# A change to a kernel

A Trainium2 kernel in raw Bass. Each change is traced through the code before it is run; then its result is given, and at the end why.

## The inputs

From the reference program:

~~~python
D_MODEL = 1024
BATCH = 1
SEQ = 1024
DEPTH = 1
GLA_HEADS = 4
GLA_DK = 64
GLA_DV = 128
GLA_QK_WIDTH = GLA_HEADS * GLA_DK
GLA_WIDTH = GLA_HEADS * GLA_DV
GATE_RANK = 16
GATE_NORMALIZER = 16.0
CHUNK = 64
CONV_WIDTH = D_MODEL // 2
CONV_GROUPS = 8
CONV_K = 3
MIX_WIDTH = GLA_WIDTH + CONV_WIDTH
D_FF = int(math.ceil(8 * D_MODEL / 3 / 256) * 256)
NORM_EPS = 1e-6
COL_Q = GLA_QK_WIDTH
COL_K = GLA_QK_WIDTH
COL_V = GLA_WIDTH
COL_G = GLA_WIDTH
COL_A = GATE_RANK
COL_CB = CONV_WIDTH
COL_CC = CONV_WIDTH
COL_CH = CONV_WIDTH
IN_COLS = COL_Q + COL_K + COL_V + COL_G + COL_A + COL_CB + COL_CC + COL_CH
CHUNK_2 = 128
A_WIDTH = D_MODEL
A_GROUPS = 8
A_GROUP_DIM = A_WIDTH // A_GROUPS
N_HEADS = 16
HEAD_DIM = 64
B_WIDTH = N_HEADS * HEAD_DIM
DILATED_PATTERNS = ((128, 1), (512, 4), (2048, 16))
BLOCK = 128
N_BRANCHES = 2
EPS = 1e-6
NEG_INF = -1e30
IN_COLS_2 = 3 * A_WIDTH + 4 * B_WIDTH + N_BRANCHES * D_MODEL
_drawn_inputs = setup_inputs
def setup_inputs(seed=0):
    out = dict(first_inputs(seed))
    for name, value in second_inputs(seed + 1).items():
        if name != "x":
            out[name + "_2"] = value
    return out
def setup_inputs(seed=0):
    import zlib
    import numpy as np
    out = dict(_drawn_inputs(seed))
    spreads = {}
    factors = {'b_gate': 8.0,
     'gla_norm_g': 6.447,
     'norm2_g': 4.673,
     'norm_f_g': 2.711,
     'b_s_2': 8.289,
     'g_v_2': 24.472}
    for name, (base, spread) in spreads.items():
        noise = np.random.default_rng([zlib.crc32(name.encode()), seed]).standard_normal(out[name].shape)
        drawn = base * np.exp(spread * noise) if base else spread * noise
        out[name] = __import__('jax').numpy.asarray(drawn.astype(out[name].dtype))
    for name, factor in factors.items():
        out[name] = (out[name] * factor).astype(out[name].dtype)
    return out
~~~

## The kernel

This version passes the check below. Parts that the changes do not touch are left out, as marked.

~~~python
import concourse.bass as bass
from concourse import mybir
from contextlib import ExitStack
import numpy as np
P = 128
D = 1024
S = 1024
KT = D // P
HALF = 512
EPS = 1e-6
GLA_HEADS, DK, DV, CHUNK, RANK = 4, 64, 128, 64, 16
NCH = S // CHUNK
NBLK = S // P
# ... lines 14 to 80 left out
class Pair:
# ... lines 82 to 89 left out
    def index(self, per=1, k=0):
        return self.count(per, k)
# ... lines 92 to 116 left out
def steps(text, before=True, done=True, head=True, first=True):
# ... lines 118 to 126 left out
AT_O = (13, 15, 18, 20)
# ... lines 128 to 133 left out
def two_blocks(nc, xT, weights, vecs, gate_up, mix_w, mix_b, dist, logm, ident, out):
# ... lines 135 to 138 left out
    with ctx:
        at = {}
        top = (nc.sbuf_base + 63) // 64 * 64
        def place(name, cols, dt=f32, offset=None, rows=P):
            nonlocal top
            shape = [rows] + (list(cols) if isinstance(cols, (list, tuple)) else [cols])
            size = 4 * int(np.prod(shape[1:]))
            if offset is None:
                offset, top = top, top + (size + 63) // 64 * 64
            at[name] = offset
            return nc.alloc_sbuf_tensor_at(name, shape, dt, offset=offset)
        XH = place("x_hi", [KT, S], f32r)
        XL = place("x_lo", [KT, S], f32r)
        WK = place("work", [20, S])
        XR = place("residual", [KT, S])
        wk, xr = at["work"], at["residual"]
# ... lines 155 to 158 left out
        IDN = place("identity", P)
        ONES = place("ones", P)
        R = place("rstd", S)
        RT = place("rstd_tokens", [4, NBLK])
# ... lines 163 to 169 stand in the diff
        ML = place("m_lo", [8, S], f32r, wk + 8 * 4 * S)
        VS = [place(f"gla_v_states{h}", [NCH, DV], f32, (xr, wk + U_V * 4096)[h // 2] + h % 2 * 8192)
              for h in range(GLA_HEADS)]
        KS = place("gla_k_s", [2, S], f32, xr + 4 * 4096)
# ... lines 174 to 180 stand in the diff
        VT = place("att_v", S, f32, xr + 8192)
        QS = place("att_q_split", S, f32r, xr + 12288)
        KH = place("att_k_hi", S, f32r, xr + 16384)
        KL = place("att_k_lo", S, f32r, xr + 20480)
        VHL = place("att_v_split", [2, NBLK, P], f32r, xr + 24576)
        DIST = place("distances", S, f32, wk)
        LOGM = place("log_counts", S, f32, wk + 4096)
        PB0 = place("att_p_early", [4, HALF], f32, wk + 2 * 4096)
# ... lines 189 to 201 left out
        WS = place("w_sums", [4, 4, P], f32, wk + 14 * 4096)
        GATE = WK[:, 16]
        UB = place("p1_p6", HALF, f32, wk + 19 * 4096)
        XSUM = place("x_sum", [4, HALF], f32, wk + 18 * 4096)
        B7, B5, B1, B6 = 2, 3, 0, 1
        ONE, TWO = WK[:, 16], WK[:, 17]
        VTOK, AVSUM = WK[:, 18], WK[:, 18]
        MIXES = place("mix_slices", [2, 2, P], f32, wk + 19 * 4096 + 2048)
# ... lines 210 to 215 stand in the diff
        def psum(name, shape):
            return ctx.enter_context(nc.psum_tensor(name, shape, f32))
        PD = psum("dense", [P, 2, S])
        PA = psum("aux", [P, 4, HALF])
# ... lines 220 to 227 left out
        def sem(name):
            return ctx.enter_context(nc.semaphore(name))
        x_in = [sem(f"x_in{k}") for k in range(KT)]
        vec_in, tab_in, gat_in = sem("vec_in"), sem("tab_in"), [sem("gat_in0"), sem("gat_in1")]
# ... lines 232 to 235 left out
        sq, acc, ss, rr, rt = sem("sq"), sem("acc"), sem("ss"), sem("rr"), sem("rt")
        dg, spr, rs = sem("diagonal"), sem("spread"), sem("rstd_there")
        a_there, last_half = sem("a_there"), sem("last_half")
# ... lines 239 to 241 left out
        s_t, m_t, mh, m_ready = sem("silu_done"), sem("m_t"), sem("mh"), sem("m_ready")
        z_mm, z_abs, z_add, ga, gd = sem("z_mm"), sem("z_abs"), sem("z_add"), sem("gla_act"), sem("gla_dve")
# ... lines 244 to 250 stand in the diff
        w_sel = sem("w_sel")
        sp_x, sp_mx, sp_t = sem("sp_x"), [sem(f"sp_mx{n}") for n in range(KT // 2)], [sem("sp_t0"), sem("sp_t1")]
# ... lines 253 to 276 left out
        SQ_NORM2, SQ_F, SQ_V, SQ_END = 8, 16, 32, 40
# ... lines 278 to 311 left out
        def bank(b):
# ... lines 313 to 327 left out
        def _(sp):
# ... lines 329 to 333 left out
            def loads(c, n):
                if n >= 2:
                    with sp.Fori(0, n // 2) as i:
                        load(Unit(c, i, 2))
                        load(Unit(c + 1, i, 2))
                if n % 2:
                    load(Unit(c + n - 1))
            for k in range(KT):
# ... lines 342 to 351 stand in the diff
                    loads(24, 2)
                if k >= 6:
                    sp.wait_ge(x_ready, 8 + k - 6 + 1)
                sp.dma_start(XR[:, k], xT[k]).then_inc(x_in[k], 16)
            loads(26, U_DUO - 26)
# ... lines 357 to 439 left out
            sp.dma_start(DIST[:], dist).then_inc(tab_in, 16)
            sp.dma_start(LOGM[:], logm).then_inc(tab_in, 16)
# ... lines 442 to 503 left out
            for t in range(2):
                tok = slice(t * HALF, (t + 1) * HALF)
                for k in range(KT):
                    if t and k in STORED_BY_ACT:
                        continue
                    if k in ENDED_BY_ACT:
                        sp.wait_ge(fin_act, len(ENDED_BY_ACT) * t + ENDED_BY_ACT.index(k) + 1)
                    else:
                        sp.wait_ge(fin, ENDED_BY_DVE.index(k) + len(ENDED_BY_DVE) * t + 1)
                    sp.dma_start(out[k][:, tok], XR[:, k, tok]).then_inc(outs, 16)
            sp.wait_ge(outs, 16 * 2 * KT)
        @block.gpsimd
        def _(pool):
# ... lines 517 to 529 left out
            pool.memset(ONES[:], 1.0).then_inc(consts, 1)
            for u in range(2, U_OUT + 2):
                split(Unit(u))
                if u == 3:
                    pool.wait_ge(rs, 1)
                    pool.memset(RESET, 1.0).then_inc(g_const, 1)
                    pool.wait_ge(g_const, 1)
                    pool.memset(RESET.rearrange("p (c t) -> p c t", t=CHUNK)[:, :, 0:1], 0.0).then_inc(g_const, 1)
# ... lines 538 to 548 left out
            def lo_half(p, i):
# ... lines 550 to 552 left out
                pool.tensor_tensor(WL[:, h // 2, at4], quarter(p, i), WH[:, h // 2, at4].bitcast(f32),
                                   ALU.subtract).then_inc(*((d_lo, 1) if i < 6 else (w_lo, 2)))
# ... lines 555 to 592 left out
        def _(pe):
            def unit(u, H=XH, L=XL, nk=KT, ready=None, between=None, half=None, banks=None):
# ... lines 595 to 601 left out
                for g, (t, k) in enumerate(order):
# ... lines 603 to 608 left out
                    tok = slice(t * HALF, (t + 1) * HALF)
                    hi, lo = (H[k][:, tok], L[k][:, tok]) if isinstance(H, list) else (H[:, k, tok], L[:, k, tok])
# ... lines 611 to 626 left out
            def token_sums(count, src, bank=0, blocks=range(NBLK)):
                pe.wait_ge(acc, count)
                for b in blocks:
# ... lines 630 to 640 stand in the diff
            pe.wait_ge(consts, 1)
            for _ in range(WARM):
                pe.matmul(PA[:, 3, 0:P], ONES[:], ONES[:], start=True, stop=True)
            def rank_part(k):
# ... lines 645 to 647 left out
                for t in range(2):
                    tok = slice(t * HALF, (t + 1) * HALF)
# ... lines 650 to 654 left out
            def q_part(k):
# ... lines 656 to 658 left out
                for t in range(2):
                    tok = slice(t * HALF, (t + 1) * HALF)
                    dst = PD[:, 1, tok]
                    pe.matmul(dst, WH[:, 1, k], XH[:, k, tok], start=(k == 0), stop=False)
                    pe.matmul(dst, WH[:, 1, k], XL[:, k, tok], start=False, stop=False)
                    last = pe.matmul(dst, WL[:, 1, k], XH[:, k, tok], start=False, stop=(k == KT - 1))
                if k == KT - 1:
                    last.then_inc(mm_done, 1)
            for k in range(KT + LAG):
                if k < KT:
                    rank_part(k)
# ... lines 670 to 681 stand in the diff
                    src = KS[:, n // 2]
                    pe.wait_ge(gd, 11 + 2 * (n // 2))
# ... lines 684 to 705 left out
            def scores(j):
# ... lines 707 to 709 left out
                else:
                    pe.wait_ge(sc_cp, 2)
                    pe.wait_ge(o_rd, 2)
                for b in range(NBLK):
                    tok = slice(b * P, (b + 1) * P)
                    for p in range(2):
                        rows = slice(p * DK, (p + 1) * DK)
# ... lines 717 to 719 left out
            def outputs(h):
                pe.wait_ge(q_put, h + 1)
                pe.wait_ge(sc_cp, 2 * (h // 2) + 2)
                if h:
                    pe.wait_ge(o_rd, h)
                for c in range(NCH):
                    last = pe.matmul(PA[:, 2 + c // 8, c % 8 * CHUNK:(c % 8 + 1) * CHUNK], VS[h][:, c],
                                     SC[:, h % 2, c // 2, c % 2 * CHUNK:(c % 2 + 1) * CHUNK],
# ... lines 728 to 739 stand in the diff
                    gate_logits()
                for n in AT_TURN.get(u, ()):
                    turn(n)
                if u in AT_KV:
                    chunk_products(AT_KV.index(u))
                if u in AT_NORM:
                    norm_sums(AT_NORM.index(u))
                if u in AT_SCORES:
                    scores(AT_SCORES.index(u))
                if u in AT_O:
                    outputs(AT_O.index(u))
            unit(Unit(U_OUT), H=MIX_H, L=MIX_L, ready=(x_ready, 8))
# ... lines 752 to 758 stand in the diff
                pe.wait_ge(*product(p, i, d_hi, w_hi))
                pe.wait_ge(*product(p, i, d_lo, w_lo))
                h = half(p, i)
                for j in range(4):
                    wh, wl = WH[:, h // 2, 4 * (h % 2) + j], WL[:, h // 2, 4 * (h % 2) + j]
                    pe.matmul(bank(b), wh, hi[:, j], start=(first and j == 0), stop=False, skip_group_check=True)
                    pe.matmul(bank(b), wh, lo[:, j], start=False, stop=False, skip_group_check=True)
                    last = pe.matmul(bank(b), wl, hi[:, j], start=False, stop=(j == 3), skip_group_check=True)
# ... lines 767 to 811 left out
            for n, tiles in enumerate(DOWN_TILES):
                of = [kept(8 * n + k) for k in range(tiles)]
                his, los = [h for h, _ in of], [x for _, x in of]
                unit(Unit(U_DOWN + 8 * n), H=his, L=los, nk=tiles, ready=(m_ready, 8 * n),
                     banks=None if n else ([(joined, 4 * DUOS)], [(evac, U_DOWN)]))
                for m in range(1, 8):
# ... lines 818 to 824 stand in the diff
                pe.wait_ge(avn, g + 1)
                if g:
                    pe.wait_ge(v_tc, 2 * g)
                for b in range(NBLK):
                    last = pe.transpose(PA[:, b // 4, b % 4 * P:(b % 4 + 1) * P],
                                        XR[:, g, b * P:(b + 1) * P], IDN[:])
                    if b % 4 == 3:
                        last.then_inc(v_tp, 1)
            def mixing(g):
# ... lines 834 to 837 left out
                for b in range(NBLK):
                    last = pe.matmul(PA[:, 2 + b // 4, b % 4 * P:(b % 4 + 1) * P],
                                     VTOK[:, b * P:(b + 1) * P], MIXES[:, g % 2, 0],
                                     start=True, stop=True)
                last.then_inc(mix_mm, 1)
# ... lines 843 to 849 stand in the diff
            def v_transposes(pair, q):
                if q == 0:
                    pe.wait_ge(v_in, pair.count(16, 16))
                for b in range(4):
                    last = pe.transpose(PA[:, q, b * P:(b + 1) * P],
                                        VT[:, (4 * q + b) * P:(4 * q + b + 1) * P], IDN[:])
                last.then_inc(vt_tp, 1)
            def score_chunk(pair, m, n):
                i, c, w = chunks_of(m)[n]
                base, sb = steps_before(m), m % 2
                bank = 0 if sb and n % 2 else 2
# ... lines 861 to 873 left out
            def turn_p(pair, m, k):
                base, sb = steps_before(m), m % 2
                bank = k % 2 if sb else 1
# ... lines 877 to 886 left out
            def weigh_v(pair, m, k):
# ... lines 888 to 891 left out
                lo = max(0, k - 4 * sb) * P
# ... lines 893 to 922 left out
            def last_sums(t, of):
                pe.wait_ge(*((acc, SQ_END + KT - 1) if of == 0 else (sq, SQ_END + KT + t)))
# ... lines 925 to 929 left out
            def last_spread(t):
                pe.wait_ge(dg, 6 + t)
# ... lines 932 to 944 left out
        def _(act):
            def split(u):
# ... lines 947 to 951 left out
                act.copy(WH[:, u.slot], WR[:, u.slot]).then_inc(w_hi, 1)
# ... lines 953 to 959 left out
            def square(src, n, scale=1.0):
                if n >= 2:
                    act.wait_ge(acc, n - 1)
                act.activation(WK[:, TMP + n % 2], src, ACT.Square, scale=scale).then_inc(sq, 1)
            def root(n, cols=slice(0, NBLK)):
                act.wait_ge(rr, n)
                act.activation(RT[:, n % 4, cols], RT[:, n % 4, cols], ACT.Sqrt).then_inc(rt, 1)
            def rstd(n, dst=R[:], bank=0):
                act.wait_ge(spr, n)
                act.copy(dst, one(PA[:, bank:bank + 2])).then_inc(rs, 1)
# ... lines 970 to 972 left out
            for k in range(KT):
                act.wait_ge(x_in[k], 16)
                act.activation(XH[:, k], XR[:, k], ACT.Copy, scale=vec(V_G1 + k)).then_inc(xh, 1)
                if k == 0:
                    act.wait_ge(w_raw[0], 16)
                    act.copy(WH[:, 0, :, 0:RANK], WR[:, 0, :, 0:RANK]).then_inc(w_hi, 1)
                if k == 1:
                    act.wait_ge(w_raw[1], 16)
                    act.copy(WH[:, 1], WR[:, 1]).then_inc(w_hi, 1)
# ... lines 982 to 984 left out
            root(1)
            for u in range(1, U_OUT):
# ... lines 987 to 992 stand in the diff
                        act.activation(ZE[j], one(PA[:, 2 * j:2 * j + 2]), ACT.Abs, bias=vec(V_BG + j)
                                       ).then_inc(z_abs, 1)
# ... lines 995 to 1010 left out
                for n in AT_TURN.get(u, ()):
# ... lines 1012 to 1015 left out
                    if i < 2:
                        act.copy(KTOK[:, blocks, i * P:(i + 1) * P], src).then_inc(g_tc, 1)
                    else:
                        of = VS[i - 2][:].rearrange("p (b e) d -> p e b d", e=2)
                        act.copy(of[rows_v(0), 0, blocks], src[rows_v(0)])
                        act.copy(of[rows_v(1), 1, blocks], src[rows_v(1)]).then_inc(g_tc, 1)
# ... lines 1022 to 1025 left out
                if u in AT_SCORES:
                    for h in (2 * AT_SCORES.index(u), 2 * AT_SCORES.index(u) + 1):
# ... lines 1028 to 1031 left out
                        for e in range(2):
                            last = act.copy(SC[rows_s(e), h % 2, :, rows_v(e)], q[:, e])
                        last.then_inc(q_put, 1)
                if u in AT_O:
                    h = AT_O.index(u)
                    act.wait_ge(o_mm, h + 1)
                    act.copy(MIXED[h], one(PA[:, 2:4])).then_inc(o_cp, 1)
# ... lines 1039 to 1045 stand in the diff
                    act.activation(GT, GT, ACT.Sqrt).then_inc(o_rs, 1)
                for k in AT_SPLIT.get(u, ()):
# ... lines 1048 to 1051 left out
                    act.copy(MIX_H[k], MIXED[k]).then_inc(xh, 1)
            def hi_part(k, src, scale=None):
                if scale is None:
                    act.copy(XH[:, k], src).then_inc(xh, 1)
# ... lines 1056 to 1073 left out
            def hi_sum(n, src, sums=0):
                act.wait_ge(t_sum, sums + n + 1)
                act.copy(TX[:, n, 0], src).then_inc(t_hi, 1)
            def hi_again(e, t, p=0):
                act.wait_ge(mm_done, units_before(p))
                act.wait_ge(t_sum, 4 if p < DUOS else 8)
                tok = slice(t * HALF, (t + 1) * HALF)
                act.copy(XHV[:, e, :, tok], XV[:, e, :, tok]).then_inc(b_hi, 1)
            def hi_half(p, i):
# ... lines 1083 to 1086 left out
                if i in (0, 1, 3, 6):
                    act.wait_ge(w_sum, 4 * p + (0, 1, 3, 6).index(i) + 1)
# ... lines 1089 to 1093 left out
            def keep_p1(p):
                act.wait_ge(prod, 6 * p + 3)
                act.wait_ge(evac, units_before(p))
                act.copy(UB[:], bank(B1)).then_inc(p1_kept, 1)
            def silu_left(p):
                act.wait_ge(prod, 6 * p + 5)
                act.wait_ge(m_t, T_DUO + p)
                act.activation(GATE[:, 0:HALF], bank(B1), ACT.Silu).then_inc(p12, 1)
# ... lines 1102 to 1104 left out
            def m_hi(t):
# ... lines 1106 to 1117 left out
                act.copy(kept(t)[0], WK[:, 12 + t % 2]).then_inc(mh, 1)
# ... lines 1119 to 1165 left out
            act.copy(WH[:, u.slot], WR[:, u.slot]).then_inc(w_hi, 1)
# ... lines 1167 to 1325 left out
            def p_hi(pair, m, k):
                base, sb = steps_before(m), m % 2
                lo = max(0, k - 4 * sb) * P
                bank = k % 2 if sb else 1
# ... lines 1330 to 1333 left out
            def o_part(pair, m):
                act.wait_ge(pv, pair.count(24, steps_before(m) + 4 + 4 * (m % 2)))
                act.copy(OT[0:DH], PA[DH:P, 3]).then_inc(o_half, 1)
# ... lines 1337 to 1343 left out
            def store(pair, m):
                if m == 0:
                    act.wait_ge(ya_up, pair.count(1, 1))
                    act.dma_start(d_ya[pair.index()], MXL[:]).then_inc(sp_ya, 16)
                elif m >= 2:
                    act.wait_ge(g_act, pair.count(4, m + 1))
                    act.dma_start((d_ga, d_gb)[m - 2][pair.index()], GAB[:, m - 2]).then_inc(sp_t[m - 2], 16)
            def store_y(pair):
                act.wait_ge(yb_up, pair.count(1, 1))
                act.dma_start(d_yb[pair.index()], Y[:]).then_inc(sp_x, 16)
# ... lines 1354 to 1407 left out
            for k in range(KT):
# ... lines 1409 to 1416 left out
                act.activation(MH[:, k], WK[:, TMP + n % 2], ACT.Copy, scale=0.5).then_inc(mh, 1)
# ... lines 1418 to 1421 left out
            for k in range(KT):
# ... lines 1423 to 1426 left out
                if k < KT - 1:
                    act.wait_ge(evac, U_WO + k + 1)
                    act.activation(WK[:, 2 + n % 2], XR[:, k], ACT.Square).then_inc(sq, 1)
            act.preload_act_table(ACT.Sqrt)
            for t in range(2):
                tok = slice(t * HALF, (t + 1) * HALF)
                act.wait_ge(evac, U_WO + KT + t)
                act.activation(WK[:, 2 + n % 2, tok], XR[:, KT - 1, tok], ACT.Square).then_inc(sq, 1)
# ... lines 1435 to 1438 left out
                act.copy(R[:, tok], PA[:, 2]).then_inc(rs, 1)
            gains(1)
            for k in STORED_BY_ACT:
                if k in ENDED_BY_ACT:
                    act.wait_ge(fin_act, len(ENDED_BY_ACT) + ENDED_BY_ACT.index(k) + 1)
                else:
                    act.wait_ge(fin, len(ENDED_BY_DVE) + ENDED_BY_DVE.index(k) + 1)
                act.dma_start(out[k][:, HALF:S], XR[:, k, HALF:S]).then_inc(outs, 16)
        @block.vector
        def _(dve):
            def lo_part(k, src, n, scale=None, H=XH, L=XL, made=xh, ready=x_ready):
                dve.wait_ge(made, n)
                if scale is None:
                    dve.tensor_tensor(L[:, k], src, H[:, k].bitcast(f32), ALU.subtract).then_inc(ready, 1)
                else:
                    dve.scalar_tensor_tensor(L[:, k], src, scale, H[:, k].bitcast(f32),
                                             ALU.mult, ALU.subtract).then_inc(ready, 1)
# ... lines 1456 to 1463 left out
            def mean_recip(n, width=D, bank=0, cols=slice(0, NBLK)):
                dst = RT[:, n % 4, cols]
# ... lines 1466 to 1471 stand in the diff
                dve.tensor_tensor(dst[:, b0 * P:b1 * P].rearrange("p (b t) -> p b t", t=P),
                                  IDN[:].unsqueeze(1).to_broadcast([P, b1 - b0, P]),
                                  RT[:, n % 4, b0:b1].unsqueeze(2).to_broadcast([P, b1 - b0, P]),
                                  ALU.mult).then_inc(dg, 1)
            nonlocal_cv = [0]
            def chain(ins):
                nonlocal_cv[0] += 1
                ins.then_inc(cv, 1)
                dve.wait_ge(cv, nonlocal_cv[0])
# ... lines 1481 to 1485 left out
            dve.tensor_tensor(WH[:, 0, :, RANK:2 * RANK], WR[:, 0, :, 0:RANK], WH[:, 0, :, 0:RANK].bitcast(f32),
                              ALU.subtract).then_inc(w_lo, 1)
            for k in range(KT):
                lo_part(k, XR[:, k], k + 1, vec(V_G1 + k))
                if k == 1:
                    dve.wait_ge(w_hi, 2)
                    dve.tensor_tensor(WL[:, 1], WR[:, 1], WH[:, 1].bitcast(f32), ALU.subtract).then_inc(w_lo, 1)
            for k in range(KT):
                add_square(k, k == 0, WK[:, TMP + 2])
            def raw(u):
                dve.wait_ge(mm_done, u + 1)
                dve.tensor_copy(WK[:, u], PD[:, u]).then_inc(evac, 1)
            dve.wait_ge(mm_done, 1)
# ... lines 1499 to 1510 stand in the diff
                    E, Z, B = ZE[j], ZZ[j], ZB[j]
                    b3 = B.rearrange("p (c t) -> p c t", t=CHUNK)
                    e3 = E.rearrange("p (c t) -> p c t", t=CHUNK)
                    if stage == 1:
# ... lines 1515 to 1521 left out
                        dve.tensor_tensor(e3, b3[:, :, CHUNK - 1:CHUNK].to_broadcast([P, NCH, CHUNK]), b3,
                                          ALU.subtract).then_inc(gd, 1)
# ... lines 1524 to 1528 left out
            def gla_decays():
# ... lines 1530 to 1533 left out
                for j in range(2):
                    dve.wait_ge(ga, 3 + j)
                    dve.wait_ge(z_add, j + 1)
                    dve.scalar_tensor_tensor(ZZ[j], ZZ[j], 0.0, ZE[j], ALU.min, ALU.subtract).then_inc(gd, 1)
                dve.wait_ge(g_const, 2)
                for j in range(2):
                    dve.wait_ge(gd, 1 + j)
                    dve.tensor_tensor_scan(ZB[j], RESET, ZZ[j], 0.0, ALU.mult, ALU.add).then_inc(gd, 1)
# ... lines 1542 to 1554 left out
            def gla_scores(h):
# ... lines 1556 to 1560 left out
                for half in range(2):
                    rows = slice(half * CHUNK, (half + 1) * CHUNK)
                    last = dve.tensor_copy(SC[rows, h % 2, :, rows], ps[rows, :, rows])
                last.then_inc(sc_cp, 1)
            def gla_norm(h):
# ... lines 1566 to 1568 left out
                dve.tensor_scalar(GT, one(PA[:, 2:4]), 1.0 / DV, EPS, ALU.mult, ALU.add).then_inc(o_rd, 1)
            def gla_gate(h):
                O = MIXED[h]
                dve.wait_ge(o_rd, h + 1)
                dve.reciprocal(GT, GT).then_inc(o_rr, 1)
# ... lines 1574 to 1576 left out
                dve.scalar_tensor_tensor(O, O, vec(V_GN), GT, ALU.mult, ALU.mult).then_inc(g_out, 1)
            for u in range(U_OUT):
# ... lines 1579 to 1608 left out
                if u in AT_KV:
                    gla_states(AT_KV.index(u))
# ... lines 1611 to 1616 stand in the diff
                    gla_gate(AT_NORM.index(u - 1))
                for k in AT_SPLIT.get(u, ()):
                    dve.wait_ge(xh, 8 + k + 1)
                    dve.tensor_tensor(MIX_L[k], MIXED[k], MIX_H[k].bitcast(f32), ALU.subtract
# ... lines 1621 to 1624 left out
            for k in range(KT):
                dve.wait_ge(x_in[k], 32)
                add_to_residual(Unit(U_OUT + k), k)
# ... lines 1628 to 1634 stand in the diff
            def gated_tile(t):
                dve.wait_ge(evac, U_GU + 2 * t + 2)
                dve.wait_ge(s_t, t + 1)
                dve.tensor_tensor(m_buffer(t), GATE, m_buffer(t), ALU.mult).then_inc(m_t, 1)
            def lo_sum(n, src, sums=0):
                dve.wait_ge(t_hi, sums + n + 1)
                dve.tensor_tensor(TX[:, n, 1], src, TX[:, n, 0].bitcast(f32), ALU.subtract).then_inc(t_lo, 1)
            def lo_again(n, e, t):
                dve.wait_ge(b_hi, n + 1)
                tok = slice(t * HALF, (t + 1) * HALF)
                dve.tensor_tensor(XLV[:, e, :, tok], XV[:, e, :, tok], XHV[:, e, :, tok].bitcast(f32),
                                  ALU.subtract).then_inc(b_lo, 1)
            def weight_sums(p):
# ... lines 1648 to 1652 left out
                dve.tensor_tensor(WS[:, 0], a11, a21, ALU.subtract).then_inc(w_sum, 1)
                dve.tensor_tensor(WS[:, 1], a21, a22, ALU.add).then_inc(w_sum, 1)
                dve.wait_ge(w_sum, 4 * p + 2)
                dve.tensor_tensor(WS[:, 2], WS[:, 1], a11, ALU.subtract).then_inc(w_sum, 1)
# ... lines 1657 to 1659 left out
                dve.tensor_tensor(WS[:, 3], a12, WS[:, 2], ALU.subtract).then_inc(w_sum, 1)
            def m_lo(t):
                dve.wait_ge(mh, t + 1)
                hi, lo = kept(t)
                dve.tensor_tensor(lo, WK[:, 12 + t % 2], hi.bitcast(f32), ALU.subtract).then_inc(m_ready, 1)
# ... lines 1665 to 1674 left out
            dve.tensor_tensor(XSUM[:], b22, b12, ALU.subtract).then_inc(t_sum, 1)
            dve.wait_ge(t_sum, 1)
            dve.tensor_tensor(b12, b12, b11, ALU.subtract).then_inc(t_sum, 1)
# ... lines 1678 to 1681 left out
            dve.tensor_tensor(XSUM[:], b22, b12, ALU.subtract).then_inc(t_sum, 1)
# ... lines 1683 to 1688 left out
            dve.tensor_tensor(b12, b21, XSUM[:], ALU.subtract).then_inc(t_sum, 1)
# ... lines 1690 to 1700 left out
            for p in range(DUOS):
# ... lines 1702 to 1708 left out
                dve.tensor_tensor(UB[:], UB[:], bank(B6), ALU.add).then_inc(joined, 1)
# ... lines 1710 to 1712 left out
                dve.tensor_tensor(up[:, right], UB[:], bank(B7), ALU.add).then_inc(joined, 1)
                dve.wait_ge(joined, 4 * p + 2)
                dve.tensor_tensor(up[:, right], up[:, right], bank(B5), ALU.add).then_inc(joined, 1)
# ... lines 1716 to 1721 left out
                dve.tensor_tensor(up[:, left], UB[:], bank(B7), ALU.add).then_inc(joined, 1)
                dve.wait_ge(mm_done, U_DUO + 2 * p + 2)
                dve.tensor_tensor(GATE[:, right], UB[:], bank(B5), ALU.add).then_inc(evac, 2)
# ... lines 1725 to 1733 left out
            for n in range(3):
                for k in range(KT):
# ... lines 1736 to 1740 left out
                    if n == 2:
                        lo_part(k, XR[:, k], 24 + k + 1, GG[:, k:k + 1])
                        for t in range(2):
# ... lines 1744 to 1746 left out
                            if k == 0:
                                dve.tensor_copy(dst, WK[:, TMP + t]).then_inc(acc, 1)
                            else:
                                dve.wait_ge(acc, m - 1)
                                dve.tensor_tensor(dst, dst, WK[:, TMP + t], ALU.add).then_inc(acc, 1)
            mean_recip(3)
            V, U = RT[:, 0], RT[:, 3]
            dve.wait_ge(ss, 4)
            dve.wait_ge(rr, 3)
            chain(dve.scalar_tensor_tensor(V, PA[:, 2, 0:NBLK], 1.0 / D, U, ALU.mult, ALU.mult))
            chain(dve.tensor_scalar(V, V, EPS, None, ALU.add))
# ... lines 1758 to 1765 stand in the diff
                                         LOGM[:], ALU.mult, ALU.add).then_inc(bias, 1)
            def head_q(pair, h):
                dve.wait_ge(q_hi, pair.count(2, h + 1))
                dve.scalar_tensor_tensor(QS[DH:P], Q2[DH:P], DH ** -0.5, QS[DH:P].bitcast(f32),
                                         ALU.mult, ALU.subtract).then_inc(q_lo, 1)
            def head_k(pair, h):
                dve.wait_ge(k_hi, pair.count(2, h + 1))
                dve.tensor_tensor(KL[:], K2[:], KH[:].bitcast(f32), ALU.subtract).then_inc(k_lo, 1)
# ... lines 1774 to 1777 left out
            def gated_pair(q):
                k = au_tile(q)
                for n, (t, of) in enumerate(((k + 1, TWO), (k, ONE))):
# ... lines 1781 to 1784 left out
                    dve.tensor_tensor(XR[:, t], XR[:, t], of, ALU.mult).then_inc(mx_upd, 1)
# ... lines 1786 to 1792 left out
            dve.tensor_tensor(XSUM[:], b22, b12, ALU.subtract).then_inc(t_sum, 1)
            dve.wait_ge(t_sum, 5)
            dve.wait_ge(sp_right, 16)
            dve.tensor_tensor(b12, b12, b11, ALU.subtract).then_inc(t_sum, 1)
# ... lines 1797 to 1800 left out
            dve.tensor_tensor(XSUM[:], b22, b12, ALU.subtract).then_inc(t_sum, 1)
# ... lines 1802 to 1805 left out
            dve.tensor_tensor(b12, b21, XSUM[:], ALU.subtract).then_inc(t_sum, 1)
# ... lines 1807 to 1814 left out
            for q in range(V_DUOS):
                p, g = DUOS + q, group(q)
                if is_av(q - 1):
                    for k in (av_tile(q - 1), av_tile(q - 1) + 1):
                        add_square(SQ_V + k, k == 0, AVSUM)
                if is_au(q - 1):
                    gated_pair(q - 1)
                if g is not None:
                    if g == 0:
                        dve.wait_ge(rs, 5)
                    dve.scalar_tensor_tensor(XR[:, g], XR[:, g], vec(V_GV + g), R[:], ALU.mult, ALU.mult
# ... lines 1826 to 1832 stand in the diff
                dve.wait_ge(sp_t[1], puts(q))
                dve.wait_ge(joined, 4 * p + 1)
                dve.tensor_tensor(TWO[:, right], UB[:], bank(B7), ALU.add).then_inc(joined, 1)
                dve.wait_ge(joined, 4 * p + 2)
                dve.tensor_tensor(TWO[:, right], TWO[:, right], bank(B5), ALU.add).then_inc(joined, 1)
# ... lines 1838 to 1844 stand in the diff
                    head_k(Pair(0), 0)
                dve.wait_ge(prod, 6 * p + 6)
                dve.tensor_tensor(TWO[:, left], UB[:], bank(B7), ALU.add).then_inc(joined, 1)
                if g is not None:
                    dve.wait_ge(mix_mm, g + 1)
                    dve.tensor_tensor(XR[:, g].rearrange("p (b t) -> p b t", t=P),
                                      PA[:, 2:4].rearrange("p a (b t) -> p (a b) t", t=P),
                                      MIXES[:, g % 2, 1].unsqueeze(1).to_broadcast([P, NBLK, P]),
                                      ALU.add).then_inc(mixed, 1)
                if q == V_DUOS - 1:
                    dve.wait_ge(b_hi, 9)
                    dve.tensor_tensor(XLV[:, 0, :, right], RIGHT_IN[:], XHV[:, 0, :, right].bitcast(f32),
                                      ALU.subtract).then_inc(b_lo, 1)
                dve.wait_ge(mm_done, units_before(p) + 2)
                dve.wait_ge(sp_t[0], puts(q))
                dve.tensor_tensor(ONE[:, right], UB[:], bank(B5), ALU.add).then_inc(evac, 2)
# ... lines 1861 to 1864 left out
            def biased(pair, m, n):
# ... lines 1866 to 1868 left out
                bank = 0 if sb and n % 2 else 2
# ... lines 1870 to 1889 left out
            def p_lo(pair, m, k):
                base, sb = steps_before(m), m % 2
                lo = max(0, k - 4 * sb) * P
                bank = k % 2 if sb else 1
                dve.wait_ge(ph, pair.count(24, base + k + 1))
                dve.tensor_tensor(PL[:, k % 2, lo:HALF], PA[:, bank, lo:HALF],
                                  PH[:, k % 2, lo:HALF].bitcast(f32), ALU.subtract).then_inc(pl, 1)
# ... lines 1897 to 1909 left out
            def stage(pair, m, before=None, done=None, head=True):
                if m == 1 and not done:
                    dve.wait_ge(sp_mx[3], 32)
                for kind, n in steps(DVE_STEPS[m % 2], bool(before), bool(done), head, m < 2):
# ... lines 1914 to 1934 left out
                    elif kind == "v" and m == 1:
                        dve.wait_ge(v_hi, pair.count(2, n + 1))
                        blk = VHL[:, :, 4 * n:4 * n + 4].rearrange("p h b d -> p b h d")
                        dve.tensor_tensor(blk[:, :, :, DH:P],
                                          PA[:, n].rearrange("p (b h d) -> p b h d", h=2, d=DH),
                                          blk[:, :, :, 0:DH].bitcast(f32), ALU.subtract).then_inc(v_lo, 1)
# ... lines 1941 to 1985 left out
            def ended(t, tiles):
                tok = slice(t * HALF, (t + 1) * HALF)
# ... lines 1988 to 1990 left out
            for t in range(2):
                tok = slice(t * HALF, (t + 1) * HALF)
# ... lines 1993 to 2013 left out
def kernel(**inputs):
# ... lines 2015 to 2028 left out
    parts = [columns(a), columns(q), columns(k), columns(v), columns(g), conv, columns(f["w_out"][0])]
# ... lines 2030 to 2067 left out
~~~

## The check

Each version is built for the chip and then run in the instruction-level simulator with its race detector on. The run must end, and the outputs must be finite and agree with the reference within bounds. A version can fail by a data race, a semaphore race, a deadlock, NaN or inf, wrong values, a read of memory that it has not written, or a refusal by the build. The simulator fills memory that was never written with NaN and refuses most reads of bytes that still belong to an earlier tile. The race detector takes semaphore waits and drains, with what follows from them, as order. Queue order serves between TensorE's matmuls and transposes, except in the row-tile case below; on another engine it does not order a compute instruction's write after an earlier compute instruction's read, whatever the distance. It also counts as data races, when nothing orders them, two engines on one PSUM bank and 32-partition quadrant, reads included; two matmuls from different row tiles of one tiling mode into one bank and quadrant; and two Pool instructions in which different Q7 cores both read or both write the same 16 partitions, the cores being counted from each operand's start partition. A wait on an engine's compute instruction covers its earlier compute instructions. Most reads of SBUF or PSUM bytes last written under another tensor's name are refused, padding included.

## Change 1, to the kernel above

~~~diff
--- before.py
+++ after.py
@@ -163,7 +163,11 @@
         GG = place("gain_product", KT)
         DEC = place("chunk_decay", [GLA_HEADS, NCH])
         STAT = place("softmax_stats", [4, 4])
-        WGU = place("gate_up_w", 2 * P, rows=2 * RANK)
+        WGU = place("gate_up_split", 2 * P, f32r, rows=6 * RANK)
+        RTH = place("rstd_tokens_hi", NBLK, f32r)
+        RTL = place("rstd_tokens_lo", NBLK)
+        RR = place("rstd_split", S, f32r, at["rstd"])
+        ONER = place("ones_split", P, f32r, at["ones"])
         TMP = 16
         WARM, LAG = 18, 2
         MH = place("m_hi", [8, S], f32r, wk)
@@ -174,7 +178,7 @@
         SC = place("gla_scores", [2, NBLK, P], f32, xr + 4 * 4096)
         KTOK = place("gla_k_tokens", [NBLK, GLA_HEADS * DK], f32, xr + 6 * 4096)
         ZE, ZZ, ZB = ([WK[:, c + j] for j in range(2)] for c in (13, 15, 17))
-        RESET, GSQ, GT = WK[:, 19], WK[:, 18], WK[:, 19]
+        RESET, GT = WK[:, 19], WK[:, 19]
         MIXED = [XR[:, 6], XR[:, 7], WK[:, U_V], WK[:, U_V + 1], WK[:, 13], WK[:, 14], WK[:, 15], WK[:, 19]]
         Q2 = place("att_q", S, f32, xr)
         K2 = place("att_k", S, f32, xr + 4096)
@@ -210,6 +214,9 @@
         RIGHT_IN = place("x_even_right", [4, HALF], f32, wk + 4 * 4096)
         R1 = WK[:, 19]
         WKR = place("work_split", [20, S], f32r, wk)
+        RAW_UP = place("gate_up_w", 2 * P, f32, wk + 14 * 4096, rows=6 * RANK)
+        A_SPLIT = place("a_split", S, f32r, wk + 13 * 4096, rows=6 * RANK)
+        GSQ_RAW, GSQ_HI, GSQ_LO = WK[:, 0], WKR[:, 18], WKR[:, 0]
         MIX_H = [WKR[:, t] for t in (9, 10, 11, 12, 2, 3, 4, 7)]
         MIX_L = [WKR[:, t] for t in (0, 1, U_V, U_V + 1, 13, 14, 15, 19)]
         PBS = [PB0, PB1]
@@ -244,7 +251,8 @@
         g_tp, g_tc, kv_mm, st_c = sem("g_tp"), sem("g_tc"), sem("kv_mm"), sem("state_c")
         g_const, sc_mm, sc_cp, sc_sel, o_mm = sem("g_const"), sem("sc_mm"), sem("sc_cp"), sem("sc_sel"), sem("o_mm")
         o_cp, o_sq, o_ss, o_rr, o_rs = sem("o_cp"), sem("o_sq"), sem("o_ss"), sem("o_rr"), sem("o_rs")
-        o_rd = sem("o_rd")
+        o_rd, o_lo = sem("o_rd"), sem("o_lo")
+        a_hi, a_lo, g_up = sem("a_hi"), sem("a_lo"), sem("gate_up_split")
         g_silu, g_out, q_put = sem("g_silu"), sem("g_out"), sem("q_put")
         av_t, av_g, avn, v_tp, v_tc, mix_mm, mixed = (sem(n) for n in
             ("av_t", "av_g", "avn", "v_tp", "v_tc", "mix_mm", "mixed"))
@@ -342,10 +350,11 @@
                 sp.dma_start(XR[:, k], xT[k]).then_inc(x_in[k], 16)
                 if k < 2:
                     load(Unit(k))
-            for r in range(2):
-                sp.dma_start(WGU[r * RANK:(r + 1) * RANK], gate_up).then_inc(tab_in, 16)
+            loads(2, 2)
             sp.dma_start(IDN[:], ident).then_inc(tab_in, 16)
-            loads(2, 22)
+            for r in range(6):
+                sp.dma_start(RAW_UP[r * RANK:(r + 1) * RANK], gate_up).then_inc(tab_in, 16)
+            loads(4, 20)
             sp.wait_ge(o_mm, GLA_HEADS)
             for k in range(KT):
                 if k == 6:
@@ -630,11 +639,12 @@
                     last = pe.matmul(PA[:, bank, b:b + 1], src[:, b * P:(b + 1) * P], ONES[:, 0:1],
                                      start=True, stop=True)
                 last.then_inc(ss, 1)
-            def spread(n, diagonals, bank=0, halves=range(2)):
+            def spread(n, hi, lo, bank=0):
                 pe.wait_ge(dg, n)
-                for t in halves:
-                    last = pe.matmul(PA[:, bank + t], ONES[:], diagonals[:, t * HALF:(t + 1) * HALF],
-                                     start=True, stop=True)
+                for t in range(2):
+                    tok = slice(t * HALF, (t + 1) * HALF)
+                    pe.matmul(PA[:, bank + t], ONER[:], hi[:, tok], start=True, stop=False)
+                    last = pe.matmul(PA[:, bank + t], ONER[:], lo[:, tok], start=False, stop=True)
                 last.then_inc(spr, 1)
             def beside(**steps):
                 return lambda g: [f() for f in steps.get(f"g{g}", ())]
@@ -670,12 +680,13 @@
                 if k >= LAG:
                     q_part(k - LAG)
             def gate_logits():
-                pe.wait_ge(tab_in, 48)
-                pe.wait_ge(a_there, 1)
+                pe.wait_ge(g_up, 2)
+                pe.wait_ge(a_hi, 2)
+                pe.wait_ge(a_lo, 1)
                 for j in range(2):
                     for t in range(2):
                         last = pe.matmul(PA[:, 2 * j + t], WGU[:, j * P:(j + 1) * P],
-                                         WK[0:2 * RANK, 0, t * HALF:(t + 1) * HALF], start=True, stop=True)
+                                         A_SPLIT[:, t * HALF:(t + 1) * HALF], start=True, stop=True)
                     last.then_inc(z_mm, 1)
             def turn(n):
                 if n < 4:
@@ -728,12 +739,13 @@
                                      start=True, stop=True)
                 last.then_inc(o_mm, 1)
             def norm_sums(h):
-                pe.wait_ge(o_sq, h + 1)
+                pe.wait_ge(o_lo, h + 1)
                 for t in range(2):
-                    last = pe.matmul(PA[:, 2 + t], ONES[:], GSQ[:, t * HALF:(t + 1) * HALF],
-                                     start=True, stop=True)
+                    tok = slice(t * HALF, (t + 1) * HALF)
+                    pe.matmul(PA[:, 2 + t], ONER[:], GSQ_HI[:, tok], start=True, stop=False)
+                    last = pe.matmul(PA[:, 2 + t], ONER[:], GSQ_LO[:, tok], start=False, stop=True)
                 last.then_inc(o_ss, 1)
-            norm1 = {2: beside(g6=[lambda: token_sums(8, WK[:, TMP + 2])], g13=[lambda: spread(1, WK[:, TMP + 3])])}
+            norm1 = {2: beside(g6=[lambda: token_sums(8, WK[:, TMP + 2])], g13=[lambda: spread(1, WKR[:, TMP + 3], WKR[:, TMP + 2])])}
             for u in range(2, U_OUT):
                 unit(Unit(u), between=norm1.get(u))
                 if u == AT_Z:
@@ -752,7 +764,7 @@
             units(U_OUT + 1, 7, H=MIX_H, L=MIX_L)
             unit(Unit(U_GU), ready=(x_ready, 16),
                  between=beside(g8=[lambda: token_sums(16, WK[:, TMP + 2])],
-                                g12=[lambda: spread(2, WK[:, TMP + 3])]))
+                                g12=[lambda: spread(2, WKR[:, TMP + 3], WKR[:, TMP + 2])]))
             for u in range(U_GU + 1, U_DUO):
                 unit(Unit(u))
             def times(p, i, hi, lo, b, first):
@@ -818,7 +830,7 @@
                     unit(Unit(U_DOWN + 8 * n + m), H=his, L=los, nk=tiles)
             unit(Unit(U_W), ready=(x_ready, 24), between=beside(
                 g8=[lambda: token_sums(31, WK[:, TMP + 2]), lambda: token_sums(32, WK[:, TMP + 3], 2)],
-                g15=[lambda: spread(3, WK[:, 8]), lambda: spread(4, WK[:, TMP + 3], 2)]))
+                g15=[lambda: spread(3, WKR[:, 8], WKR[:, 10]), lambda: spread(4, WKR[:, TMP + 3], WKR[:, 11], 2)]))
             for d in range(1, V_DIRECT):
                 unit(Unit(U_W + d))
             def gating_transposes(g):
@@ -843,7 +855,7 @@
             for q in range(V_DUOS):
                 g, parts = group(q), {}
                 if q == 5:
-                    parts = dict(beside3=lambda: token_sums(SQ_V + 8, AVSUM), beside5=lambda: spread(5, VTOK))
+                    parts = dict(beside3=lambda: token_sums(SQ_V + 8, AVSUM), beside5=lambda: spread(5, WKR[:, 18], RR[:]))
                 elif g is not None:
                     parts = dict(beside2=lambda: gating_transposes(g), beside5=lambda: mixing(g))
                 pair_of_units(DUOS + q, **parts)
@@ -987,6 +999,9 @@
                 split(Unit(u + 2))
                 if u == 2:
                     rstd(1)
+                    act.wait_ge(a_there, 1)
+                    for r in (0, 4 * RANK):
+                        act.copy(A_SPLIT[r:r + 2 * RANK], WK[0:2 * RANK, 0]).then_inc(a_hi, 1)
                 if u == AT_Z:
                     act.wait_ge(z_mm, 2)
                     for j in range(2):
@@ -1039,7 +1054,9 @@
                     act.wait_ge(o_cp, h + 1)
                     if h:
                         act.wait_ge(o_ss, h)
-                    act.activation(GSQ, MIXED[h], ACT.Square).then_inc(o_sq, 1)
+                    act.activation(GSQ_RAW, MIXED[h], ACT.Square).then_inc(o_sq, 1)
+                    act.wait_ge(o_sq, 2 * h + 1)
+                    act.copy(GSQ_HI, GSQ_RAW).then_inc(o_sq, 1)
                 if u - 1 in AT_NORM:
                     h = AT_NORM.index(u - 1)
                     act.wait_ge(o_rr, h + 1)
@@ -1466,6 +1483,15 @@
                 dve.wait_ge(ss, n)
                 chain(dve.tensor_scalar(dst, PA[:, bank, cols], 1.0 / width, EPS, ALU.mult, ALU.add))
                 dve.reciprocal(dst, dst).then_inc(rr, 1)
+            def diagonals_split(n, hi, lo):
+                dve.wait_ge(rt, n)
+                chain(dve.tensor_copy(RTH[:], RT[:, n % 4]))
+                chain(dve.tensor_tensor(RTL[:], RT[:, n % 4], RTH[:].bitcast(f32), ALU.subtract))
+                for dst, of in ((hi, RTH[:].bitcast(f32)), (lo, RTL[:])):
+                    last = dve.tensor_tensor(dst.rearrange("p (b t) -> p b t", t=P),
+                                             IDN[:].unsqueeze(1).to_broadcast([P, NBLK, P]),
+                                             of.unsqueeze(2).to_broadcast([P, NBLK, P]), ALU.mult)
+                last.then_inc(dg, 1)
             def diagonals(n, dst, blocks=range(NBLK)):
                 dve.wait_ge(rt, n)
                 b0, b1 = blocks[0], blocks[-1] + 1
@@ -1499,12 +1525,20 @@
             dve.tensor_copy(WK[0:2 * RANK, 0], PD[0:2 * RANK, 0]).then_inc(evac, 1)
             raw(1)
             mean_recip(1)
-            dve.wait_ge(tab_in, 48)
-            diagonals(1, WK[:, TMP + 3])
+            dve.wait_ge(tab_in, 112)
+            diagonals_split(1, WKR[:, TMP + 3], WKR[:, TMP + 2])
+            dve.tensor_copy(WGU[:], RAW_UP[:]).then_inc(g_up, 1)
+            dve.wait_ge(g_up, 1)
+            low = slice(4 * RANK, 6 * RANK)
+            dve.tensor_tensor(WGU[low], RAW_UP[low], WGU[low].bitcast(f32), ALU.subtract).then_inc(g_up, 1)
             dve.wait_ge(evac, 2)
             dve.wait_ge(rs, 1)
             for u, rows in ((0, slice(0, 2 * RANK)), (1, slice(0, P))):
                 dve.tensor_tensor(WK[rows, u], WK[rows, u], R[rows], ALU.mult).then_inc(a_there, 1)
+            dve.wait_ge(a_there, 1)
+            dve.wait_ge(a_hi, 1)
+            dve.tensor_tensor(A_SPLIT[2 * RANK:4 * RANK], WK[0:2 * RANK, 0], A_SPLIT[0:2 * RANK].bitcast(f32),
+                              ALU.subtract).then_inc(a_lo, 1)
             def gla_gates(stage):
                 for j in range(2):
                     q, k = WK[:, U_Q + j], WK[:, U_K + j]
@@ -1611,6 +1645,10 @@
                 if u in AT_SCORES:
                     for p in range(2):
                         gla_scores(2 * AT_SCORES.index(u) + p)
+                if u in AT_O:
+                    h = AT_O.index(u)
+                    dve.wait_ge(o_sq, 2 * h + 2)
+                    dve.tensor_tensor(GSQ_LO, GSQ_RAW, GSQ_HI.bitcast(f32), ALU.subtract).then_inc(o_lo, 1)
                 if u in AT_NORM:
                     gla_norm(AT_NORM.index(u))
                 if u - 1 in AT_NORM:
@@ -1628,7 +1666,7 @@
                 lo_part(k, XR[:, k], 16 + k + 1, vec(V_G2 + k))
                 add_square(SQ_NORM2 + k, k == 0, WK[:, TMP + 2])
             mean_recip(2)
-            diagonals(2, WK[:, TMP + 3])
+            diagonals_split(2, WKR[:, TMP + 3], WKR[:, TMP + 2])
             dve.wait_ge(rs, 2)
             dve.tensor_tensor(GG[:], vec(V_GF, KT), vec(V_H2, KT), ALU.mult).then_inc(gd, 1)
             dve.wait_ge(gd, GD_ALL + 1)
@@ -1758,8 +1796,8 @@
             chain(dve.reciprocal(V, V))
             chain(dve.tensor_tensor(V, V, U, ALU.mult))
             dve.sem_inc(rr, 1)
-            diagonals(3, WK[:, 8])
-            diagonals(4, WK[:, TMP + 3])
+            diagonals_split(3, WKR[:, 8], WKR[:, 10])
+            diagonals_split(4, WKR[:, TMP + 3], WKR[:, 11])
             dve.wait_ge(rs, 4)
             def head_bias(pair, h):
                 dve.scalar_tensor_tensor(BH[:], DIST[:], VEC[:, bass.ds(pair.index(2, V_SL + h), 1)],
@@ -1826,7 +1864,7 @@
                                              ).then_inc(avn, 1)
                 if q == 5:
                     mean_recip(5)
-                    diagonals(5, VTOK)
+                    diagonals_split(5, WKR[:, 18], RR[:])
                 dve.wait_ge(prod, 6 * p + 4)
                 dve.wait_ge(p1_kept, p + 1)
                 dve.tensor_tensor(UB[:], UB[:], bank(B6), ALU.add).then_inc(joined, 1)
@@ -1838,7 +1876,7 @@
                 if q < V_DUOS - 1:
                     weight_sums(p + 1)
                 else:
-                    dve.wait_ge(tab_in, 80)
+                    dve.wait_ge(tab_in, 144)
                     dve.wait_ge(d_lo, 6 * p + 2)
                     head_bias(Pair(0), 0)
                     head_q(Pair(0), 0)
~~~

### Trace

1. The diff, hunk by hunk.
- Placement: WGU becomes f32r with 96 rows. RTH and RTL are new. RR (f32r) lies at "rstd" and ONER ("ones_split", f32r) lies at "ones".
- GSQ is removed from the WK[:, 18] aliases.
- RAW_UP lies in work slot 14 and A_SPLIT in slot 13. GSQ_RAW and GSQ_LO use slot 0, and GSQ_HI uses slot 18.
- Semaphores o_lo, a_hi, a_lo and g_up are added.
- SP loads units 2 and 3, then the identity, then six gate_up copies, then 20 units.
- PE: `spread` takes hi and lo and multiplies by ONER. `gate_logits` uses 96 rows. `norm_sums` uses ONER with GSQ_HI and GSQ_LO. The norm1, norm2, norm3/4 and norm5 calls pass WKR slots 19/18, 19/18, 8/10, 19/11 and 18/RR.
- ACT: two A_SPLIT copies are added, and the square now writes GSQ_RAW and then GSQ_HI.
- DVE: `diagonals_split` is added, WGU and A_SPLIT low parts are built, GSQ_LO is built at AT_O, and tab_in waits become 112 and 144.

2. Counts on tab_in. The identity gives 16 and the six gate_up loads give 96, so 112 in all. DVE waits for 112, the full total issued so far. DIST and LOGM add 32, giving 144, and the last wait is `dve.wait_ge(tab_in, 144)`. Both waits take full totals, so partial DMA completions cannot satisfy them.

3. Gate weights. RANK is 16, so the six DMAs fill RAW_UP rows 0 to 95. `dve.tensor_copy(WGU[:], RAW_UP[:])` writes all 96 rows under WGU's name. After `dve.wait_ge(g_up, 1)`, rows 64 to 95 become raw minus hi. Both SBUF inputs start at partition 64, the same quadrant. PE waits g_up 2.

4. Gate activations. ACT waits a_there 1, which DVE gives on WK[0:32, 0]. The copies go to A_SPLIT rows 0..31 and 64..95, raising a_hi to 1 and 2. DVE waits a_hi 1 and writes rows 32..63, with both inputs starting at partition 0. PE waits a_hi 2 and a_lo 1. The products are hi·hi, hi·lo of the activation, and lo·hi of the weight, which is the intended split. All 96 rows are written under "a_split" before PE reads them.

5. Could norm 1 deadlock? DVE's `diagonals_split(1, ...)` needs rt 1, from ACT's `root(1)` before its unit loop. It raises dg to 1. PE's spread raises spr, ACT's `rstd(1)` raises rs, and only then does DVE pass `dve.wait_ge(rs, 1)`. DVE raises a_there next, which releases ACT. The chain has no cycle.

6. Inside `diagonals_split`: RTH is written and waited on through `chain`, and RTL likewise. Two outputs follow, and dg is raised on the second, which covers the first. The lo output for norm 1 lands in slot 18, where the square sums were read by PE. `dve.wait_ge(ss, n)` in mean_recip orders that read before the overwrite. Writer and reader both use "work_split" for slots 18 and 19.

7. RR for norm 5 covers the bytes of R. DVE writes them as RR and PE reads RR[:]. ACT's later rstd rewrites R under its own name after spr, so R's later readers find it under "rstd". That pair of names is handled.

8. Who writes ONER? The only write visible for those bytes is `pool.memset(ONES[:], 1.0).then_inc(consts, 1)`, under the name "ones". ONER is declared as `place("ones_split", P, f32r, at["ones"])`, a separate tensor at the same offset and not a bitcast of ONES. Because the name is new, any write to it would have to be an added line. The added lines use it only in `pe.matmul(PA[:, bank + t], ONER[:], hi[:, tok], ...)`, its lo partner, and the two matmuls of norm_sums. No copy or memset goes to ONER.

9. Does another fact rescue the read? The wait on consts orders the time but does not change the name. The check refuses most reads of bytes last written under another tensor's name. Elsewhere the code crosses dtypes with `.bitcast(f32)` on the same tensor, or writes through the name that is later read, as with WKR and RR. Here neither happens. The first such read is spread(1, ...) at g13 of unit 2, reached on every schedule after token_sums at g6. The values themselves would be right, since 1.0 is exact. The builder could also object to an f32r operand whose producer wrote f32, but the Trainium skill does not say that.

10. The GLA norm. ACT writes GSQ_RAW in slot 0, o_sq reaches 2h+1, then GSQ_HI takes it to 2h+2. DVE waits 2h+2 and overwrites slot 0 as WKR after reading it as WK. PE waits o_lo h+1. For h=1, ACT waits o_ss 1 before rewriting slot 0, so PE's reads are finished. For h=3 the values are o_sq 7 and 8.

11. Slot 0 is also MIX_L[0]. If AT_SPLIT put tile 0 before the last head's square at unit 20, its low part would be destroyed. AT_SPLIT's values are left out, so this stays undecided. The other users of slots 10, 11, 13 and 14 at the new moments are partly left out too.

12. Weighing. Counts, waits and splits hold where printed. Slot 0 is a possible later fault. The ONER read is met first, during unit 2, and does not depend on timing. The forecast is a refused read of bytes that belong to "ones", with a refusal by the build as the nearest alternative.

Verdict before the run: it reads memory that it has not written, or goes out of bounds (chance of passing: 10 in 100).

### Result

The version read memory that it had not written, or went out of bounds.

~~~text
RuntimeError: Attempt to read data for sbuf tensor ones_split_68 (id: 25) accessed memory that's potentially conflicting with
  - ones_58 (line 149, 
~~~

## Trying a fix

Steps 8 and 9 found it: `ones_split_68` in the message is ONER and `ones_58` is ONES, whose memset last wrote the bytes; the message is cut after line 149. A repair needs one tensor with an f32r writer, because ONES is still read as f32.

~~~diff
--- before.py
+++ after.py
@@ -158,5 +158,6 @@
         VEC = place("vectors", VECS)
         IDN = place("identity", P)
-        ONES = place("ones", P)
+        ONER = place("ones", P, f32r)
+        ONES = ONER[:].bitcast(f32)
         R = place("rstd", S)
         RT = place("rstd_tokens", [4, NBLK])
@@ -168,5 +169,5 @@
         RTL = place("rstd_tokens_lo", NBLK)
         RR = place("rstd_split", S, f32r, at["rstd"])
-        ONER = place("ones_split", P, f32r, at["ones"])
+        RAW_ONES = place("ones_raw", P, f32, at["rstd"])
         TMP = 16
         WARM, LAG = 18, 2
@@ -254,4 +255,5 @@
         o_rd, o_lo = sem("o_rd"), sem("o_lo")
         a_hi, a_lo, g_up = sem("a_hi"), sem("a_lo"), sem("gate_up_split")
+        raw_ones = sem("raw_ones")
         g_silu, g_out, q_put = sem("g_silu"), sem("g_out"), sem("q_put")
         av_t, av_g, avn, v_tp, v_tc, mix_mm, mixed = (sem(n) for n in
@@ -537,5 +539,7 @@
                 if n % 2:
                     split(Unit(c + n - 1))
-            pool.memset(ONES[:], 1.0).then_inc(consts, 1)
+            pool.memset(RAW_ONES[:], 1.0).then_inc(raw_ones, 1)
+            pool.wait_ge(raw_ones, 1)
+            pool.tensor_copy(ONER[:], RAW_ONES[:]).then_inc(consts, 1)
             for u in range(2, U_OUT + 2):
                 split(Unit(u))
~~~

ONER and ONES become one tensor, written by an f32r copy, and `consts` still rises once, now after the copy. The raw ones borrow R's bytes, whose first printed write follows PE's spread and hence `consts`, so no space is added. Risks are a left-out use of ONES that a bitcast view does not serve, and a fault in slot 0 or another left-out slot that the refused read hid. Passing is somewhat likelier than not. Chance of passing: 66 in 100.

The patched version failed with a data race.

~~~text
RaceCondition: Single-core race (core 0)
WRITE(rstd_tokens_hi_65) without proper synchronization with prior op READ(rstd_tokens_hi_65) which is DVE instruction #524, but this WRITE is only synchronized with DVE instructions through #523.
Prior Instruction I-14492 : DVE TensorTensor wait:S[dve_step]>=37 out=[dt.float32r@work_split_105_set+8192:[[20480, 128], [1, 1024]]] in=[dt.float32@identity_57_set:[[128, 128], [0, 8], [1, 128]], dt.float32@rstd_tokens_hi_65_set:[[8, 128], [1, 8], [0, 128]]] op=AluOpType.mult 
Current Instruction I-14495 : DVE TensorCopy wait:S[rt]>=4 out=[dt.float32r@rstd_tokens_hi_65_set:[[8, 128], [1, 8]]] in=[dt.float32@rstd_tokens_60_set:[[32, 128], [1, 8]]]  update:S[dve_step]++1
~~~

### A second try, on top of the first

The refused read of `ones_split` is gone, and another fault that it hid now shows. In the message, I-14492 is the multiply of `diagonals_split(3, ...)`: it reads RTH (`rstd_tokens_hi_65`) and writes the work slot at byte 8 * 4096 of `work_split`. I-14495 is the first `tensor_copy` of `diagonals_split(4, ...)`, with `rt` at 4, and rewrites RTH. The multiply is DVE instruction #524, but the copy is ordered only through #523. Change 1 made every call share RTH and RTL, and the two multiplies follow the last `chain` wait, so nothing on DVE waits for them; queue order does not order a write after a read. The call's `last` raises `dg`, to n - 1 after call n - 1. A wait on that count in `diagonals_split` covers both multiplies and serves every later call.

~~~diff
--- before.py
+++ after.py
@@ -1489,4 +1489,6 @@
                 dve.reciprocal(dst, dst).then_inc(rr, 1)
             def diagonals_split(n, hi, lo):
+                if n > 1:
+                    dve.wait_ge(dg, n - 1)
                 dve.wait_ge(rt, n)
                 chain(dve.tensor_copy(RTH[:], RT[:, n % 4]))
~~~

The wait covers the second multiply of the previous call, and with it the first, before RTH or RTL is rewritten. DVE raises `dg` itself, once per call, and PE's `spread(n, ...)` waits agree with that count, so no cycle arises. What remains is whatever the race hid: left-out users of slot 11 at norm 4, and left-out readers of R's bytes when norm 5 writes RR. Passing is the likelier outcome. Chance of passing: 74 in 100.

The patched version passed the check.

The pass confirms the wait on `dg` against the race, a cure by the order rules; not run on a chip. It gives up only the start of call 4's first copy before call 3's last multiply has completed. "Nothing on DVE waits for them" holds between calls 3 and 4, but `dve.wait_ge(g_up, 1)` covers call 1. "A repair needs one tensor with an f32r writer" is unproven: a separate placement could serve.

## Why change 1 failed

Two rules decide the case, and both come from the check's description. Most reads of bytes last written under another tensor's name are refused. On an engine other than TensorE, queue order does not order a compute instruction's write after an earlier compute instruction's read.

For the first, the kernel before the change read `ONES[:]` directly, which protected it. For these matmuls there was no memory error to cure: on the code's evidence a chip would read the same 1.0 values, written before PE's wait on `consts`, so only the checker objects.

For the second, the old `diagonals` read `RT[:, n % 4]` itself and shared no scratch between calls, which protected it. That fault is one of order and not of names. Only the rewrite of `RTH` lacked a wait: the `chain` on that copy also covers the earlier read of `RTL`.

The trace in hindsight. Step 8 decided the first fault by listing every write to those bytes, and step 9 applied the name rule. One clause is false: step 12's "Counts, waits and splits hold where printed", because a wait was missing between two printed calls. Recounted: tab_in 16 + 96 = 112, then 144; WGU rows 6 × 16 = 96; o_sq 7 and 8 for h = 3.

Step 6 looked at one call only and left the reuse of `RTH` and `RTL` between calls 3 and 4 unexamined; the first failing run stopped before it could report that race, and the second run showed it.

Step 9's doubt about an f32r operand written as f32 was not borne out for change 1: its run ended at the refused read in the simulator, after the build; the patched version fills `ONER` by an f32r copy. Step 11's slot 0 doubt rested on the left-out `AT_SPLIT`. The patched version keeps that layout and passes, so the check finds no fault there.

To carry over. When a change places a second tensor at an existing offset to obtain another dtype, find, for each read under either name, the last write to those bytes; if it was made under the other name, this simulator refuses most such reads even when the bytes and their order are right, while a bitcast of the written tensor is accepted. When a helper gains scratch tensors, trace two calls in a row: on an engine other than TensorE, the second call's first write to each scratch tensor must be ordered, by a wait on that read or on something later or by an explicit drain, after the first call's last read of that tensor.
